# A change to a kernel

A Trainium2 kernel in raw Bass. Each change is traced through the code before it is run; then its result is given, and at the end why.

## The inputs

From the reference program:

~~~python
D_MODEL = 1024
BATCH = 1
SEQ = 256
DEPTH = 2
HEAD_DIM = 64
N_MOBA_HEADS = D_MODEL // (2 * HEAD_DIM)
N_DSA_HEADS = D_MODEL // (2 * HEAD_DIM)
MOBA_WIDTH = N_MOBA_HEADS * HEAD_DIM
DSA_WIDTH = N_DSA_HEADS * HEAD_DIM
MIX_WIDTH = MOBA_WIDTH + DSA_WIDTH
ROPE_THETA = 500000.0
ROPE_DIM = HEAD_DIM // 4
MOBA_BLOCK = 256
MOBA_TOPK = 3
MOBA_Q_CHUNK = 32
N_IDX_HEADS = 8
IDX_DIM = 64
DSA_TOPK = 256
DSA_Q_CHUNK = 64
D_FF = 2816
CONV_WIDTH = 3
NORM_EPS = 1e-6
N_MOD = 6
PROJ_WIDTH = 3 * MOBA_WIDTH + 3 * DSA_WIDTH + N_IDX_HEADS * IDX_DIM + IDX_DIM + N_IDX_HEADS
D_MIX = D_MODEL
S5_WIDTH = D_MIX // 2
S5_GROUP_CH = 16
S5_GROUPS = S5_WIDTH // S5_GROUP_CH
S5_STATE = 64
S5_CHUNK = 128
GLA_WIDTH = D_MIX - S5_WIDTH
GLA_HEADS = 4
GLA_DK = GLA_WIDTH // 2
GLA_HEAD_K = GLA_DK // GLA_HEADS
GLA_HEAD_V = GLA_WIDTH // GLA_HEADS
GLA_GATE_RANK = 16
GLA_GATE_TAU = 16.0
GLA_CHUNK = 64
IN_COLS = S5_WIDTH + 2 * GLA_DK + 2 * GLA_WIDTH + GLA_GATE_RANK
N_EXPERTS = 8
def setup_inputs(seed=0):
    out = dict(first_inputs(seed))
    for name, value in second_inputs(seed + 1).items():
        if name != "x":
            out[name + "_2"] = value
    return out
def setup_inputs(seed=0):
    import zlib
    import numpy as np
    out = dict(_drawn_inputs(seed))
    spreads = {}
    factors = {'g_post_mix': 3.225,
     'g_pre_ffn': 2.961,
     'b_conv': 3.409,
     'g_post_ffn': 4.053,
     'mod_b_2': 3.206,
     's5_lam_re_2': 64.0,
     's5_lam_im_2': 33.832,
     's5_log_dt_2': 35.912,
     's5_b_re_2': 35.408,
     's5_b_im_2': 54.616,
     's5_c_re_2': 43.696,
     's5_c_im_2': 38.544,
     's5_b_glu_2': 64.0,
     'gla_b_alpha_2': 8.0,
     'gla_head_gain_2': 5.808,
     'ln_mix_b_2': 2.721,
     'moe_b_router_2': 5.621,
     'ln_ffn_b_2': 2.839}
    for name, (base, spread) in spreads.items():
        noise = np.random.default_rng([zlib.crc32(name.encode()), seed]).standard_normal(out[name].shape)
        drawn = base * np.exp(spread * noise) if base else spread * noise
        out[name] = jnp.asarray(drawn.astype(out[name].dtype))
    for name, factor in factors.items():
        out[name] = (out[name] * factor).astype(out[name].dtype)
    return out
~~~

## The kernel

This version passes the check below. Parts that the changes do not touch are left out, as marked.

~~~python
import math
import numpy as np
import concourse.bass as bass
from concourse import mybir
F32 = mybir.dt.float32
F32R = mybir.dt.float32r
U8 = mybir.dt.uint8
ALU = mybir.AluOpType
ACT = mybir.ActivationFunctionType
AX = mybir.AxisListType
P = 128
D = 1024
S = 256
NT = S // P
KD = D // P
LAYERS = 4
NMOD = 6
HD = 64
NH = 8
ROPE = HD // 4
TOPK = S // 4
PROJ1 = 3 * NH * HD * 2 + 8 * 64 + 64 + 8
# ... lines 23 to 25 left out
CW = 256
ADA = NMOD * D // CW
AT = ADA - 1
ADA_MIX = 14
# ... lines 30 to 32 left out
REGION = 20224
SLOT = KD * CW
# ... lines 35 to 51 left out
GROUPS = FF[3] // MW
CAP = P
OVER = 32
# ... lines 55 to 63 left out
STEP = {what: j for j, what in enumerate(TURN)}
# ... lines 65 to 90 left out
    key = np.arange(S)
# ... lines 92 to 116 left out
        self.count, self.at, self.owner = {}, {}, {}
    def of(self, engine):
        return Done(self, engine)
    def until(self, *event):
        return self.sems[event[0]], self.known[event]
# ... lines 122 to 127 left out
        self.signals, self.engine, self.last = signals, engine, None
    def begin(self):
        self.before = dict(self.signals.count)
# ... lines 131 to 137 left out
        s.at[event] = s.count[name]
# ... lines 139 to 146 left out
        s.at[event] = s.count[name]
# ... lines 148 to 208 left out
def program(nc, A, out, sems, known):
    sig = Signals(sems, known)
    until, within = sig.until, sig.within
# ... lines 212 to 217 left out
    def split(ap):
        return bass.AP(parts[ap.tensor.name], ap.offset, ap.ap)
    def whole(ap):
        return split(ap).bitcast(F32)
    plan = chunk_plan()
    where = {key: i for i, (key, _) in enumerate(plan)}
    x = sb("x", NT * D).rearrange("p (t d) -> p t d", t=NT)
    xn = sb_split("xn", NT * D).rearrange("p (t d) -> p t d", t=NT)
    hT = sb_split("hT", KD * S).rearrange("p (k s) -> p k s", k=KD)
    ring = sb_split("ring", SLOTS * SLOT)
    mod_gate = sb("mod_gate", 3 * D).rearrange("p (m d) -> p m d", m=3)
# ... lines 229 to 235 left out
    rows = sb("rows", 2 * D).rearrange("p (m d) -> p m d", m=2)
    ffn_rows = sb_split("ffn_rows", 8 * S)
    hf = ffn_rows[:, 0:4 * S].rearrange("p (b s) -> p b s", b=4)
    ffn_tmp = ffn_rows[:, 4 * S:8 * S].rearrange("p (b s) -> p b s", b=4)
# ... lines 240 to 245 left out
    before = sb("before_sb", NE * NE).rearrange("p (a b) -> p a b", a=NE)
# ... lines 247 to 261 left out
    region = sb_split("region", REGION)
    class Carve:
        def __init__(self, at=0):
            self.at = at
        def __call__(self, pattern, **sizes):
            n = math.prod(sizes.values())
            v = region[:, self.at:self.at + n]
            self.at += n
            assert self.at <= REGION, self.at
# ... lines 271 to 278 stand in the diff
    idx_acc = c1("", t=NT, s=S)
    idx_work = c1("", t=NT, s=S)
    dsa_mask = c1("", t=NT, s=S)
    rope_t = c1("", v=4, t=NT, h=16, f=8)
    top8 = c1("", t=NT, n=8)
    w_idx = c1("", t=NT, n=8)
    att_nm = c1("", u=12, h=4)
# ... lines 286 to 294 stand in the diff
    eC = c2("", j=16, s=S)
    eS = c2("", j=16, s=S)
    uT = c2("", c=4, s=S)
    gqT = c2("", c=2, s=S)
    gkT = c2("", c=2, s=S)
    aT = c2("", s=S)
# ... lines 301 to 310 left out
    h_states = [(h5[:, 0, 0], h5[:, 0, 1]), (h5[:, 1, 0], h5[:, 1, 1]),
                (ffn_rows[:, 1024:1536].rearrange("p (j s) -> p j s", j=2), ffn_rows[:, 1536:2048].rearrange("p (j s) -> p j s", j=2)),
# ... lines 313 to 320 left out
    w_hi = [low("", n=SLOT), low("", n=SLOT), high("", n=SLOT), high("", n=SLOT)]
# ... lines 322 to 329 left out
    scT = ffn_rows[:, 0:1024].rearrange("p (b j c i) -> p b j c i", b=2, j=2, c=2)
# ... lines 331 to 335 left out
    earlier = cm("", n=P)
# ... lines 337 to 366 left out
    psum = [nc.alloc_psum_tensor(f"bank{i}", [P, 512], F32)[:, :] for i in range(8)]
    bank_of = {}
# ... lines 369 to 372 left out
    def loaded(key, r=None, back=0):
        i = where[key]
        n, each = 16 * (i // SLOTS + 1), 16 * CHUNKS // SLOTS
        return sems[f"slot_loaded{i % SLOTS}"], n if r is None else r * each + n - back * each
# ... lines 377 to 382 left out
    def col(l, name, n=1, at=0):
        r = (PROW if l < 2 else PROW2)[name] + at
        b = 2 * l + r // P if l < 2 else 4 + l - 2
        return pcol[:, b, r % P:r % P + n]
# ... lines 387 to 391 left out
    def source(key, turn=None):
# ... lines 393 to 420 left out
    def chunk(key):
        _, k, n = source(key)
        return slot(key)[:, 0:k * n].rearrange("p (k n) -> p k n", k=k)
# ... lines 424 to 428 left out
        key = ("in", l, n)
        return in_hi[(PROJ_ORDER.index(n) - IN_WHOLE) % len(in_hi)].rearrange("p (k n) -> p k n", k=KD), chunk(key)
    def moe_parts(e, j):
        key = ("moe", 3, e, j)
# ... lines 433 to 437 left out
        return ("pe_used", "out", l, 3) if stage == "mix" else ("pe_used", "down", l, 0, ffn_groups(l) - 1)
# ... lines 439 to 446 left out
    with nc.Block() as block:
        @block.tensor
        def _(pe):
# ... lines 450 to 472 left out
            def ada_sum(l, part, q, first):
                key = ("ada", l, q)
                pe.wait_ge(*loaded(key))
# ... lines 476 to 480 left out
                m.then_inc(*done("pe_used", *key))
# ... lines 482 to 518 left out
            def hT_ready(l, stage):
                pe.wait_ge(*until("hT", l, stage, 2))
                pe.wait_ge(*until("hTd", l, stage, 3))
            def first_projections(l):
# ... lines 523 to 532 left out
                def hT_half(t):
                    pe.wait_ge(*until("hT", l, "t", t, 2))
                    pe.wait_ge(*until("hTd", l, "t", t, 3))
                def half(i, t):
                    n, o = first[i]
                    key = ("in", l, n)
                    pe.wait_ge(*loaded(key))
# ... lines 540 to 553 left out
            def in_tokens(l, n, among=None):
                key = ("in", l, n)
                pe.wait_ge(*loaded(key))
# ... lines 557 to 564 left out
            def in_tokens_split(l, n):
# ... lines 566 to 569 left out
                pe.wait_ge(*until("w_lo", "in", l, n))
                wh, w = in_part(l, n)
                o = bank(key, ("in_out", l, n)).rearrange("p (t n) -> p t n", t=NT)
                for t in range(NT):
                    ts = slice(t * P, (t + 1) * P)
# ... lines 575 to 577 left out
            def in_features(l, n, among, parts=(0, 1)):
# ... lines 579 to 582 left out
                if parts[0] == 0:
                    pe.wait_ge(*loaded(key))
# ... lines 585 to 616 left out
            def attention(l):
# ... lines 618 to 621 left out
                for u in range(len(UNITS1) + 2):
# ... lines 623 to 656 left out
                    if u >= 2:
                        g, t, n = UNITS1[u - 2]
                        heads = unit_heads(t, n)
                        if n == 0:
# ... lines 661 to 664 left out
                            bank_of[("o", l, g, t)] = b
                            o[g, t] = psum[b]
                        pe.wait_ge(*until("att_pT", l, u - 2))
                        for i, h in enumerate(heads):
                            for kb in range(t + 1):
                                at = (i * (t + 1) + kb) * P
                                vc = 1536 * g + 1024 + h * HD
                                m = nc.tensor.matmul(o[g, t][:, h * HD:(h + 1) * HD], att_pT[:, (u - 2) % 2, at:at + P],
                                                     proj[:, kb, vc:vc + HD], start=kb == 0, stop=kb == t)
# ... lines 674 to 676 left out
                pe.wait_ge(*until("oT_out", l, 1))
# ... lines 678 to 682 left out
                pe.wait_ge(*until("oT_out", l, 3))
            def o_transposes(l, g, among):
                for t in range(NT):
                    pe.wait_ge(*until("att_on", l, g, t))
                for b in (2 * g, 2 * g + 1):
                    transposes(("oT", l, b), ("oT_out", l, b),
                               [(i * S + t * P, xn[:, t, (2 * b + i) * P:(2 * b + i + 1) * P])
                                for i in range(2) for t in range(NT)], among)
# ... lines 691 to 707 stand in the diff
                    m.then_inc(*done("pe_used", "y", l, "mix"))
            def out_second(l):
                for n in (2, 3):
                    out_tokens(l, n, 0)
                if l < 2:
                    for n in (2, 3):
                        out_tokens(l, n, 1)
                    return
                for c in range(2):
                    for n in (2, 3):
                        pe.wait_ge(*loaded(("out", l, n)))
                        for k in range(2):
                            m = nc.tensor.matmul(y_tiles[2 + c], hT[:, 2 * n + k, P:2 * P], chunk(("out", l, n))[:, k, c * 512:(c + 1) * 512],
                                                 start=False, stop=n + k == 4, skip_group_check=True)
                        if c:
                            m.then_inc(*done("pe_used", "out", l, n))
                    if c == 0:
                        m.then_inc(*done("pe_tile", "y", l, "mix"))
            def product(o, a_hi, a_lo, b_hi, b_lo, start, stop):
                nc.tensor.matmul(o, split(a_hi), split(b_hi), start=start, stop=False, skip_group_check=True)
                nc.tensor.matmul(o, split(a_lo), split(b_hi), start=False, stop=False, skip_group_check=True)
                return nc.tensor.matmul(o, split(a_hi), split(b_lo), start=False, stop=stop, skip_group_check=True)
            def ffn(l):
                tiles = [None] * 4
                up_banks = range(3)
                def up(g):
                    keys = [("up", l, 0, g, m) for m in (0, 1)]
                    for i in range(2):
                        o = bank(("up", l, 0, 2 * g + i), ("up_out", l, 0, 2 * g + i), up_banks)
                        for m, key in enumerate(keys):
                            if i == 0:
                                pe.wait_ge(*until("w_lo", *key))
                            w, wh = chunk(key), hi_part(key)
                            for k in range(KD):
                                sl = slice(i * P, (i + 1) * P)
                                if (g, m, i, k % 2) == (0, 0, 0, 0):
                                    pe.wait_ge(*until("hT_lo", l, k // 2))
                                last = product(o[:, m * S:(m + 1) * S], wh[:, k, sl], w[:, k, sl], hT_hi[:, k, :], hT[:, k, :],
# ... lines 746 to 748 left out
                            elif i == 1:
                                last.then_inc(*done("pe_used", "up", l, g))
                def down_part(f, t, cols=(0, 1)):
                    key = ("down", l, 0, f // 2)
                    w, wh = chunk(key), hi_part(key)
                    pe.wait_ge(*until("up_out", l, 0, f))
                    ts = slice(t * P, (t + 1) * P)
                    for c in cols:
                        cs = slice(c * 512, (c + 1) * 512)
# ... lines 758 to 760 left out
                def down(g):
# ... lines 762 to 766 left out
                    last.then_inc(*done("pe_used", "down", l, 0, g))
                def last_downs(gs):
                    for t, cols in ((0, (0, 1)), (1, (0,)), (1, (1,))) if l == 2 else ((0, (0, 1)), (1, (0, 1))):
                        for g in gs:
# ... lines 771 to 773 left out
                            if t and cols[-1]:
                                last.then_inc(*done("pe_used", "down", l, 0, g))
                            elif g == gs[-1]:
                                last.then_inc(*(done("pe_tile", "y", l, "ffn") if t else done("pe_used", "y", l, "ffn")))
# ... lines 778 to 799 left out
            def mixer_two(l):
# ... lines 801 to 805 left out
                norm_tiles(l, "mix", b_turned)
# ... lines 807 to 883 left out
                def glu(b):
                    key = ("glu", l)
                    pe.wait_ge(*loaded(key))
# ... lines 887 to 895 left out
                def late_tokens(t):
                    key = ("in", l, GLA_CHUNK)
                    pe.wait_ge(*loaded(key))
# ... lines 899 to 923 left out
                for n, half in enumerate(LEVELS):
# ... lines 925 to 927 left out
                    for t in range(NT):
                        for c in range(2):
                            for par in range(2):
                                r = 64 * par
                                at = c * S + t * P
                                kk = gK[r:r + 64, (n + 1) % 2, at:at + P] if half else gkT[r:r + 64, c, t * P:(t + 1) * P]
# ... lines 934 to 961 left out
            def route():
# ... lines 963 to 966 left out
                for b in range(4):
                    pe.wait_ge(*until("hTd" if b % 2 else "hT", 3, "ffn", b))
# ... lines 969 to 986 left out
            def mixture():
# ... lines 988 to 1005 left out
                def over_products(j, n, late=False):
# ... lines 1007 to 1009 left out
                    if not late:
                        pe.wait_ge(*loaded(("moe", 3, "wide", j), n, 1))
                    if what == "down":
                        if a == 0:
                            pe.wait_ge(*until("act_chain", "over_hT", g))
# ... lines 1015 to 1044 left out
                def body(e, r):
                    now, before_ = turn_waits(e, r)
                    wide = e == "wide"
                    for j, (what, g, a) in enumerate(TURN):
# ... lines 1049 to 1061 left out
                        if what == "down":
                            for i in range(2):
                                hs = slice((2 * a + i) * P, (2 * a + i + 1) * P)
                                for c in range(2):
                                    cs = slice(c * 512, (c + 1) * 512)
# ... lines 1067 to 1093 left out
                        if j + wide in Z_AT and before_:
                            i = Z_AT[j + wide]
                            if i == 0:
                                pe.wait_ge(*until("dve_chain", "over_x"))
                                pe.wait_ge(*until("act_chain", "over_spread"))
# ... lines 1099 to 1160 left out
            norm_tiles(0, "mix")
# ... lines 1162 to 1203 left out
        def _(sp):
# ... lines 1205 to 1208 left out
            for i, (key, _) in enumerate(plan[:body]):
# ... lines 1210 to 1212 left out
                sp.dma_start(chunk(key), src).then_inc(sems[f"slot_loaded{i % SLOTS}"], 16)
            sp.wait_ge(*until("turns"))
            n = sp.value_load(turns[0:1, 0:1], min_val=NE - 2, max_val=TURNS - 2)
            with sp.Fori(0, n) as r:
                turn = sp.value_load(turns[0:1, bass.ds(r + 1, 1)], min_val=0, max_val=NE - 1)
                for c in range(CHUNKS):
# ... lines 1219 to 1222 left out
                    sp.dma_start(chunk(key), src).then_inc(sems[f"slot_loaded{(body + c) % SLOTS}"], 16)
            turn = sp.value_load(turns[0:1, TURNS - 1:TURNS], min_val=0, max_val=NE - 1)
            for c in range(CHUNKS):
# ... lines 1226 to 1228 left out
                sp.dma_start(chunk(key), src).then_inc(sems[f"slot_loaded{(body + c) % SLOTS}"], 16)
# ... lines 1230 to 1235 left out
        def _(pool):
# ... lines 1237 to 1243 left out
            def table_step(l, k, h0):
# ... lines 1245 to 1256 left out
                nc.gpsimd.tensor_tensor(oc, oc, ta, ALU.subtract).then_inc(*done("pool_chain", l, k, h0, 4))
# ... lines 1258 to 1278 left out
            def mixture():
                def body(e, r):
                    now, _ = turn_waits(e, r)
                    for j in range(CHUNKS):
                        if by_pool(j):
# ... lines 1284 to 1287 left out
                            nc.gpsimd.tensor_tensor(split(w), w, whole(hi), ALU.subtract).then_inc(*done("moe_lo_pool", j, e))
# ... lines 1289 to 1296 left out
            def rotate(l, u):
# ... lines 1298 to 1310 left out
                nc.gpsimd.tensor_tensor(h[0], h[0], p5[:, 0], ALU.subtract).then_inc(*done("pool_chain", l, "r", u, 4))
# ... lines 1312 to 1337 left out
            for l in range(LAYERS):
# ... lines 1339 to 1343 left out
                else:
                    pool.wait_ge(*until("pe_used", "down", l - 1, 0, ffn_groups(l - 1) - 1))
# ... lines 1346 to 1365 left out
        def _(act):
# ... lines 1367 to 1370 left out
            def run(out_, in_, func, *event, **kw):
                return nc.scalar.activation(out_, in_, func, **kw).then_inc(*done(*event))
# ... lines 1373 to 1381 left out
            def norm_out(l, stage):
                act.wait_ge(*until("scales", l, stage))
                scale, shift = modulation(l, stage)
                for b in (0, 2):
                    p_ = tile("norm", l, stage, b)
                    for i in range(2):
                        k = 2 * b + i
                        name = ("hT", l, stage, b) if i else ("hT_half", l, stage, b)
                        run(hT[:, k, :], p_[:, i * S:(i + 1) * S], ACT.Identity, *name,
                            scale=scale[:, k:k + 1], bias=shift[:, k:k + 1])
            def norm_halves(l):
                act.wait_ge(*until("scales", l, "mix"))
                scale, shift = modulation(l, "mix")
                for t in range(NT):
                    for b in (0, 2):
                        act.wait_ge(*until("pe_tile", "norm_t", l, t, b))
                        p_ = psum[bank_of["norm", l, "mix", b]]
                        for i in range(2):
                            k = 2 * b + i
                            name = ("hT", l, "t", t, b) if i else ("hT_half", l, "mix", t, b)
                            run(hT[:, k, t * P:(t + 1) * P], p_[:, i * S + t * P:i * S + t * P + P], ACT.Identity, *name,
                                scale=scale[:, k:k + 1], bias=shift[:, k:k + 1])
            def norm_split(l):
                act.wait_ge(*until("scales", l, "ffn"))
                scale, shift = modulation(l, "ffn")
                def high_part(b):
                    run(split(hT_hi[:, 2 * b:2 * b + 2, :]), hT[:, 2 * b:2 * b + 2, :], ACT.Copy, "hT_hi", l, b)
                for b in (0, 2):
                    p_ = tile("norm", l, "ffn", b)
                    for i in range(2):
                        k = 2 * b + i
                        run(hT[:, k, :], p_[:, i * S:(i + 1) * S], ACT.Identity, "hT_half", l, "ffn", b, i,
                            scale=scale[:, k:k + 1], bias=shift[:, k:k + 1])
# ... lines 1415 to 1440 left out
            def in_leading(l, i):
                n = PROJ_ORDER[i]
                act.wait_ge(*loaded(("in", l, n)))
# ... lines 1444 to 1446 left out
                run(split(hi), w, ACT.Copy, "w_hi", "in", l, n)
# ... lines 1448 to 1453 left out
            def mixer_one(l):
# ... lines 1455 to 1463 left out
                act.wait_ge(*(until("hT", 1, "t", 1, 2) if l else until("hT", 0, "mix", 2)))
                for b in range(4):
                    run(split(hT_hi[:, 2 * b:2 * b + 2, :]), hT[:, 2 * b:2 * b + 2, :], ACT.Copy, "hT_hi", l, "in", b)
                for i, n in enumerate(PROJ_ORDER):
# ... lines 1468 to 1470 left out
                    if i == 4:
                        for j in range(2):
                            p_ = tile("qk", l, 0, "qi", j)
                            run(qk[:, 0, 2 * j:2 * j + 2, :].rearrange("p c s -> p (c s)"), p_, ACT.Copy, "qk_out", l, "qi", j)
                        p_ = tile("kiT", l)
                        run(kiT, p_[:, 0:S], ACT.Copy, "kiT_out", l)
                    if 6 <= i < 9:
                        for t, n2 in IDX_PAIRS[i - 6]:
# ... lines 1479 to 1482 left out
                            run(idx_r[:, order % 2, :], p_, ACT.Relu, "idx_relu", l, t, n2, scale=0.125)
                for b, name in ((1, "mq"), (2, "mk")):
                    for j in range(2):
                        p_ = tile("qk", l, b, name, j)
                        run(qk[:, b, 2 * j:2 * j + 2, :].rearrange("p c s -> p (c s)"), p_, ACT.Copy, "qk_out", l, name, j,
                            scale=0.125 if b == 1 else 1.0)
                def o_squares(g, t):
                    act.wait_ge(*until("att_o", l, g, t))
                    act.wait_ge(*done.prev())
                    run(junk[:, 0:512], xn[:, t, g * 512:(g + 1) * 512], ACT.Square, "o_ssq", l, g, t,
                        accum_out=stat[:, 16 + 2 * g + t:17 + 2 * g + t])
                def o_turned(bs):
                    for b in bs:
# ... lines 1496 to 1503 stand in the diff
                            for j in range(2):
                                p_ = tile("qk", l, b, name, j)
                                run(qk[:, b, 2 * j:2 * j + 2, :].rearrange("p c s -> p (c s)"), p_, ACT.Copy, "qk_out", l, name, j,
                                    scale=0.125 if b == 0 else 1.0)
                    act.wait_ge(*until("att_max", l, u))
                    if u >= 2:
                        act.wait_ge(*until("pe_tile", "pT", l, u - 2))
                    kn = (t + 1) * P
                    heads = unit_heads(t, n)
                    for i, h in enumerate(heads):
                        event = ("att_exp", l, u) if i == len(heads) - 1 else ("act_chain", l, "exp", u, i)
                        run(att_p[:, u % 2, i * kn:(i + 1) * kn], att_s[:, u % 2, i * kn:(i + 1) * kn], ACT.Exp, *event,
# ... lines 1516 to 1523 stand in the diff
                    p_ = tile("BT", l, r)
                    run(Bst[:, r].rearrange("p c n -> p (c n)"), p_, ACT.Copy, "bst", l, r)
                norm_out(l, "mix")
                feats = {8: aT[0:16, :], 0: uT[:, 0:2, :], 1: uT[:, 2:4, :], 2: gqT, 3: gkT}
                def features_out(n):
                    p_ = tile("in", l, n)
                    dst = feats[n] if n == 8 else feats[n].rearrange("p c s -> p (c s)")
                    run(dst, p_[0:16, 0:S] if n == 8 else p_, ACT.Copy, "in_out", l, n, scale=0.125 if n == 2 else 1.0)
# ... lines 1532 to 1534 left out
                run(gz[:, 1], gz[:, 1], ACT.Exp, "act_chain", l, "lse")
# ... lines 1536 to 1538 left out
                def token_out(n):
                    p_ = tile("in", l, n).rearrange("p (t n) -> p t n", t=NT)
                    run(vg[:, :, (n - 4) * CW:(n - 3) * CW], p_, ACT.Copy if n < 6 else ACT.Silu, "in_out", l, n)
# ... lines 1542 to 1545 left out
                def blocks(n):
                    h = LEVELS[n]
                    for par in range(2):
                        p_ = tile("lv", l, n, par).rearrange("p (a i) -> p a i", a=4)
                        o = scT[:, par].rearrange("p j c i -> p (j c) i")
                        for r in range(0, P, 2 * h):
                            last = r + 2 * h == P
                            run(o[r:r + h, :, r + h:r + 2 * h], p_[r:r + h, :, r + h:r + 2 * h], ACT.Copy,
                                *(("gla_blocks", l, n, par) if last else ("act_chain", l, "block", n, par, r)))
# ... lines 1555 to 1560 left out
                for m, half in enumerate([P] + LEVELS[:-1]):
                    act.wait_ge(*until("gla_d", l, half))
                    run(gD[:, m % 2, :], gD[:, m % 2, :], ACT.Exp, "gla_e", l, half, scale=1.0 / 16)
                    if m == 1:
                        gelu(1)
                        for par in range(2):
                            p_ = tile("off", l, par)
                            run(scO[:, par].rearrange("p c i -> p (c i)"), p_[:, 0:S], ACT.Copy, "gla_blocks", l, "off", par)
# ... lines 1569 to 1605 left out
            def mixture():
                def leading_part(e, r, j):
                    key = ("moe", 3, e, j)
                    now, before_ = turn_waits(e, r)
                    act.wait_ge(*loaded(key, r, int(e == "wide")))
# ... lines 1611 to 1616 left out
                def picked(e, r):
                    for b in range(2):
                        act.wait_ge(*(until("moe_picked", b, e) if r is None else within(r, 0, "moe_picked", b, e)))
                        for i in range(4):
                            k = 4 * b + i
                            run(xg[:, k, :], psum[2 + b][:, i * CAP:(i + 1) * CAP], ACT.Identity, "moe_xg", k, e,
                                scale=scale_col[:, 1, k:k + 1], bias=mod_col[:, 1, 24 + k:25 + k])
# ... lines 1624 to 1688 left out
            def leading(key):
                chunks = ffn_chunks(key[1])
                i = chunks.index(key)
                act.wait_ge(*loaded(key))
                if i >= len(w_hi):
                    act.wait_ge(*until(*chunk_used(chunks[i - len(w_hi)])))
# ... lines 1695 to 1713 left out
            def ffn(l):
                groups = ffn_groups(l)
                for g in range(groups):
# ... lines 1717 to 1721 left out
                    for f in (2 * g, 2 * g + 1):
                        p_ = tile("up", l, 0, f)
                        if l < 2:
                            if g:
                                act.wait_ge(*until("up_act", l, 0, f - 2))
                            run(ffn_tmp[:, f % 2, :], p_[:, 0:S], ACT.Identity, "tap", l, f,
                                scale=col(l, "w_conv", 1, 44 + f), bias=col(l, "b_conv", 1, f))
# ... lines 1729 to 1777 left out
            run(stat[:, 61:62], x[:, 0, 0:1], ACT.Copy, "param_rows")
            for b in range(2):
                p_ = tile("param", b)
                n = 512 if b == 0 else 256
                run(pcol[:, 4 * b:4 * b + n // P, :].rearrange("p n c -> p (n c)"), p_[:, 0:n], ACT.Copy, "pcol", b)
            for l in range(LAYERS):
                if l < 2:
# ... lines 1785 to 1790 stand in the diff
                    post_squares(l, "mix", 0)
                    post_squares(l, "mix", 1)
                    squares(l, "ffn", (0,))
                if l < 3:
                    leading(("up", l, 0, 0, 1))
# ... lines 1796 to 1801 left out
                if l == 3:
# ... lines 1803 to 1805 left out
                    for g in range(2):
                        run(router_out[32 * g:32 * g + NE, :], p_[32 * g:32 * g + NE, 0:S], ACT.Copy, "router_out", g)
# ... lines 1808 to 1818 left out
        def _(dve):
            done = sig_dve
            v = nc.vector
            def tile(*key):
                dve.wait_ge(*until("pe_tile", *key))
                return psum[bank_of[key]]
# ... lines 1825 to 1827 left out
            def link():
                chain[0] += 1
                return done("dve_chain", chain[0])
            def acc_out(l, part, last):
                dve.wait_ge(*until("pe_used", "ada", l, last))
                o = psum[bank_of["ada", l, part]][:, 0:CW]
                if part == "rest":
                    v.tensor_tensor(mod_acc, o, mod_acc, ALU.add).then_inc(*done("mod_acc", l, part))
                else:
                    v.tensor_copy(mod_acc, o).then_inc(*done("mod_acc", l, part))
            def columns_out(l, part, q0, q1):
                p_ = tile("columns", l, part)[:, 0:2 * ADA].rearrange("p (i q) -> p q i", i=2)
                bias = col(l, "b_ada" if l < 2 else "mod_b_2", 2 * (q1 - q0), 2 * q0).rearrange("p (q i) -> p q i", i=2)
# ... lines 1841 to 1854 left out
            def rstd(dst, src, scale, eps, *key):
                v.tensor_scalar(dst, src, scale, eps, ALU.mult, ALU.add).then_inc(*done("variance", *key))
                dve.wait_ge(*until("rstd", *key))
            def variance(dst, src, scale, eps, *key):
                v.tensor_scalar(dst, src, scale, eps, ALU.mult, ALU.add).then_inc(*done("variance", *key))
            def scales(l, stage):
# ... lines 1861 to 1864 left out
                if l < 2:
                    v.scalar_tensor_tensor(dst, s, 1.0, col(l, "g_pre_" + stage, 8), ALU.add, ALU.mult).then_inc(*done("scales", l, stage))
# ... lines 1867 to 1876 left out
            def rest(key):
                dve.wait_ge(*until("w_hi", *key))
                v.tensor_tensor(split(chunk(key)), chunk(key), whole(hi_part(key)), ALU.subtract).then_inc(*done("w_lo", *key))
# ... lines 1880 to 1886 left out
            def norm(l, stage):
                scale, shift = modulation(l, stage)
# ... lines 1889 to 1894 left out
            def norm_halves(l):
                scale, shift = modulation(l, "mix")
# ... lines 1897 to 1907 left out
            def norm_split(l):
                scale, shift = modulation(l, "ffn")
                def low_part(b):
                    dve.wait_ge(*until("hT_hi", l, b))
                    h = hT[:, 2 * b:2 * b + 2, :]
                    v.tensor_tensor(split(h), h, whole(hT_hi[:, 2 * b:2 * b + 2, :]), ALU.subtract).then_inc(*done("hT_lo", l, b))
# ... lines 1914 to 1921 left out
            def rope(l, c0, heads, *event):
                a = proj[:, :, c0:c0 + heads * HD].rearrange("p t (h d) -> p t h d", d=HD)
                x1, x2 = a[:, :, :, 0:8], a[:, :, :, 8:16]
                for t in range(NT):
# ... lines 1926 to 1934 left out
                    v.tensor_tensor(y1, ta, tb, ALU.subtract).then_inc(*link())
                    v.tensor_tensor(y2, tc, td, ALU.add).then_inc(*(done(*event) if t else link()))
            def in_low(l, n):
                dve.wait_ge(*until("w_hi", "in", l, n))
                hi, w = in_part(l, n)
                v.tensor_tensor(split(w), w, whole(hi), ALU.subtract).then_inc(*done("w_lo", "in", l, n))
# ... lines 1941 to 1973 left out
            def attention(l):
                n_units = len(UNITS1)
                def spread(g, t):
                    i = 2 * g + t
                    dve.wait_ge(*until("o_ssq", l, g, t))
                    variance(stat[:, 36 + i:37 + i], stat[:, 16 + i:17 + i], 1.0 / 512, 1e-6, l, "o", g, t)
                def finish(g, t):
                    i = 2 * g + t
# ... lines 1982 to 1987 stand in the diff
                        kn, nh = (t + 1) * P, 2 if t else 4
                        p_ = tile("sc", l, u)
                        if u >= 2:
                            dve.wait_ge(*until("att_exp", l, u - 2))
                        s = att_s[:, u % 2, :].rearrange("p (h k) -> p h k", h=nh)
                        mask = (dsa_mask if g else causal)[:, t, 0:kn].unsqueeze(1).broadcast_to([P, nh, kn])
# ... lines 1994 to 2010 left out
                    if u >= 2:
                        g, t, n = UNITS1[u - 2]
                        if n == (3 if t else 1):
                            dve.wait_ge(*until("pe_tile", "pv", l, u - 2))
                            v.reciprocal(att_ri[:, g, t, :], att_rs[:, g, t, :]).then_inc(*link())
                            after()
                            o = psum[bank_of["o", l, g, t]].rearrange("p (h d) -> p h d", d=HD)
                            v.tensor_tensor(xn[:, t, g * 512:(g + 1) * 512].rearrange("p (h d) -> p h d", d=HD), o,
                                            att_ri[:, g, t, :].unsqueeze(2).broadcast_to([P, NH, HD]), ALU.mult)\
                                .then_inc(*done("att_o", l, g, t))
                    if u in (6, 10, 12):
# ... lines 2022 to 2030 stand in the diff
                after()
                v.tensor_tensor(gate, gate, rows[:, 0, :], ALU.mult).then_inc(*link())
            def post_root(l, stage):
                gate = mod_gate[:, 0 if stage == "mix" else 1 + l % 2, :]
                nl, nstage = (l, "ffn") if stage == "mix" else (l + 1, "mix")
                def gated(t, c):
                    sl = slice(c * 512, (c + 1) * 512)
# ... lines 2038 to 2041 left out
                    v.tensor_tensor(xn[:, t, sl], psum[bank_of["y", l, stage, 2 * t + c]], gate[:, sl], ALU.mult)\
                        .then_inc(*(done("y_gated", l, stage, t, 1) if c else link()))
                def squared(t):
                    v.tensor_scalar(stat[:, 40 + t:41 + t], stat[:, 8 + 2 * t:9 + 2 * t], 1.0 / D, 1e-6, ALU.mult, ALU.add).then_inc(*link())
                    dve.wait_ge(*until("y_ssq", l, stage, 2 * t + 1))
                    after()
                    v.scalar_tensor_tensor(stat[:, 42 + t:43 + t], stat[:, 9 + 2 * t:10 + 2 * t], 1.0 / D, stat[:, 40 + t:41 + t],
# ... lines 2049 to 2070 left out
            def post_layer(l, stage):
                gate = mod_gate[:, 0 if stage == "mix" else 1 + l % 2, :]
                columns = ((56, 57, 58), (12, 13, 14))
                def gated(t, c):
                    i, sl = 2 * t + c, slice(c * 512, (c + 1) * 512)
                    dve.wait_ge(*until(*(("pe_tile", "y", l, stage) if (t, c) == (1, 0) else y_ready(l, stage, t))))
                    v.scalar_tensor_tensor(xn[:, t, sl], gate[:, sl], 1.0, psum[bank_of["y", l, stage, i]], ALU.add, ALU.mult)\
# ... lines 2078 to 2108 left out
            def last_norm(n):
# ... lines 2110 to 2125 left out
                for t, (mu, var, rs) in enumerate(columns):
                    v.scalar_tensor_tensor(xn[:, t, :], x[:, t, :], stat[:, mu:mu + 1], rows[:, 0, :], ALU.subtract, ALU.mult).then_inc(*link())
# ... lines 2128 to 2133 left out
            def mixture():
# ... lines 2135 to 2179 left out
                def other_places():
                    rest_ = wide[:, 1:NE - 1].unsqueeze(1).broadcast_to([P, NT, NE - 2])
                    for what, to in ((rank_of, place), (cb, weight)):
                        last_ = what[:, :, NE - 1:NE].broadcast_to([P, NT, NE - 2])
                        after()
                        v.tensor_tensor(mine[:, :, 1:NE - 1], last_, what[:, :, 1:NE - 1], ALU.subtract).then_inc(*link())
# ... lines 2186 to 2244 left out
                def y_low(now, e):
                    for c in range(2):
                        cs = slice(c * 512, (c + 1) * 512)
                        dve.wait_ge(*now("moe_y", c))
                        v.tensor_tensor(split(moe_y_lo[:, cs]), psum[6 + c], whole(moe_y[:, cs]), ALU.subtract).then_inc(*done("moe_y_lo", c, e))
                def x_part(e, r):
                    for b in range(2):
                        ks = slice(4 * b, 4 * b + 4)
                        dve.wait_ge(*(until("moe_xg_hi", b, e) if r is None else within(r, 0, "moe_xg_hi", b, e)))
                        v.tensor_tensor(split(xg[:, ks, :]), xg[:, ks, :], whole(xg_hi[:, ks, :]), ALU.subtract).then_inc(*done("moe_xg_lo", b, e))
                def low_part(j, e, now):
                    dve.wait_ge(*now("moe_hi", j))
                    hi, w = moe_parts(e, j)
                    v.tensor_tensor(split(w), w, whole(hi), ALU.subtract).then_inc(*done("moe_lo", j, e))
                def over_x_parts():
# ... lines 2260 to 2262 left out
                    scale = scale_col[:, 1, :].unsqueeze(2).broadcast_to([P, KD, OVER])
                    shift = mod_col[:, 1, 24:24 + KD].unsqueeze(2).broadcast_to([P, KD, OVER])
                    v.tensor_tensor(over_x, p_, scale, ALU.mult).then_inc(*link())
                    after()
                    v.tensor_tensor(over_x, over_x, shift, ALU.add).then_inc(*done("dve_chain", "over_x"))
                def over_product(g):
                    dve.wait_ge(*until("pe_tile", "over", STEP["up", g, 1]))
                    dve.wait_ge(*until("act_chain", "over_silu", g))
                    if g:
                        dve.wait_ge(*until("pe_tile", "over_turned", g - 1))
                    v.tensor_tensor(over_h, psum[2 + g % 2][:, P:2 * P], over_s, ALU.mult).then_inc(*done("dve_chain", "over_h", g))
                def body(e, r):
                    now, before_ = turn_waits(e, r)
                    wide_ = e == "wide"
                    product = {STEP["up", g, 1] + 2: g for g in range(GROUPS)}
# ... lines 2278 to 2349 left out
                for c, cs in enumerate(halves):
                    v.tensor_tensor(y_gated[:, cs], psum[6 + c], gate[:, cs], ALU.mult).then_inc(*done("post", 3, "ffn", "y", c))
                for c, cs in enumerate(halves):
                    dve.wait_ge(*until("moe_y_last", c))
                    v.tensor_tensor(split(moe_y_lo[:, cs]), y_gated[:, cs], whole(moe_y[:, cs]), ALU.subtract).then_inc(*done("moe_y_lo", c, "last"))
                dve.wait_ge(*until("pe_tile", "over_done"))
                for c, cs in enumerate(halves):
                    r = slice(64 * c, 64 * c + 64)
                    v.tensor_tensor(over_gated[r, :], psum[5][r, :], gate[r, cs], ALU.mult).then_inc(*done("post", 3, "ffn", "over_y", c))
                dve.wait_ge(*until("act_chain", "over_y"))
                v.tensor_tensor(split(over_y_lo), over_gated, whole(over_y), ALU.subtract).then_inc(*done("dve_chain", "over_y_lo"))
                last_norm(n)
            def ffn(l):
                def low_down(g):
                    key = ("down", l, 0, g)
                    dve.wait_ge(*until("w_hi", *key))
                    v.tensor_tensor(split(chunk(key)), chunk(key), whole(hi_part(key)), ALU.subtract).then_inc(*done("w_lo_down", l, g))
                groups = ffn_groups(l)
                for g in range(groups):
# ... lines 2369 to 2373 left out
                    for f in (2 * g, 2 * g + 1):
# ... lines 2375 to 2388 left out
                        v.tensor_copy(split(hf_hi[f % 4]), hf[:, f % 4, :]).then_inc(*link())
                        after()
                        v.tensor_tensor(split(hf[:, f % 4, :]), hf[:, f % 4, :], whole(hf_hi[f % 4]), ALU.subtract).then_inc(*done("up_out", l, 0, f))
# ... lines 2392 to 2409 left out
            def s5_params(l, half):
# ... lines 2411 to 2413 left out
                def ts(o, i, a, b, f, g=None):
# ... lines 2415 to 2477 left out
            def s5(l):
# ... lines 2479 to 2482 left out
                def c_parts():
# ... lines 2484 to 2490 left out
                    v.tensor_tensor(o0, o0, tmp, ALU.subtract).then_inc(*link())
# ... lines 2492 to 2495 left out
                    v.scalar_tensor_tensor(o1, o1, -1.0, tmp, ALU.mult, ALU.subtract).then_inc(*done("cst", l))
# ... lines 2497 to 2503 left out
                def gate_sums():
# ... lines 2505 to 2507 left out
                    v.scalar_tensor_tensor(z, gb.rearrange("p c s -> p (c s)"), 0.0, gz[:, 1].rearrange("p c s -> p (c s)"), ALU.min, ALU.subtract).then_inc(*link())
# ... lines 2509 to 2522 left out
                for u in range(8):
# ... lines 2524 to 2533 left out
                    v.tensor_tensor(re, w5[:, 1], re, ALU.subtract).then_inc(*link())
# ... lines 2535 to 2544 left out
                    if u in DVE_UNITS:
# ... lines 2546 to 2553 left out
                        v.tensor_tensor(h[0], h[0], im, ALU.subtract).then_inc(*link())
# ... lines 2555 to 2563 left out
            def gla(l, y_sum):
# ... lines 2565 to 2569 left out
                def factors(m):
# ... lines 2571 to 2574 left out
                    v.tensor_tensor(d[:, :, 0:h], mid, b[:, :, 0:h], ALU.subtract).then_inc(*link())
                    v.tensor_tensor(d[:, :, h:2 * h], b[:, :, h:2 * h], mid, ALU.subtract).then_inc(*done("gla_d", l, h))
# ... lines 2577 to 2622 left out
            def route():
# ... lines 2624 to 2633 left out
                v.tensor_tensor(sh, lg, m1[:, :, 0:1].broadcast_to([P, NT, NE]), ALU.subtract).then_inc(*done("moe_shift"))
# ... lines 2635 to 2674 left out
            for l in range(LAYERS):
# ... lines 2676 to 2681 left out
                if l < 2:
                    for i, n in enumerate(PROJ_ORDER):
                        if i == IN_WHOLE - 1:
                            dve.wait_ge(*until("pe_tile", "in", l, n))
                            for b in range(4):
                                dve.wait_ge(*until("hT_hi", l, "in", b))
                                h = hT[:, 2 * b:2 * b + 2, :]
                                v.tensor_tensor(split(h), h, whole(hT_hi[:, 2 * b:2 * b + 2, :]), ALU.subtract).then_inc(*done("hT_lo", l, "in", b))
                        if IN_WHOLE <= i + 2 < len(PROJ_ORDER):
                            in_low(l, PROJ_ORDER[i + 2])
                        if i == 2:
# ... lines 2693 to 2696 left out
                            v.tensor_scalar(w_idx, proj[:, :, WI:WI + 8], float(np.float32(8 ** -0.5)), None, ALU.mult).then_inc(*link())
# ... lines 2698 to 2775 left out
~~~

## The check

Each version is built for the chip and then run in the instruction-level simulator with its race detector on. The run must end, and the outputs must be finite and agree with the reference within bounds. A version can fail by a data race, a semaphore race, a deadlock, NaN or inf, wrong values, a read of memory that it has not written, or a refusal by the build. The simulator fills memory that was never written with NaN and refuses most reads of bytes that still belong to an earlier tile. The race detector takes semaphore waits and drains, with what follows from them, as order. Queue order serves between TensorE's matmuls and transposes, except in the row-tile case below; on another engine it does not order a compute instruction's write after an earlier compute instruction's read, whatever the distance. It also counts as data races, when nothing orders them, two engines on one PSUM bank and 32-partition quadrant, reads included; two matmuls from different row tiles of one tiling mode into one bank and quadrant; and two Pool instructions in which different Q7 cores both read or both write the same 16 partitions, the cores being counted from each operand's start partition. A wait on an engine's compute instruction covers its earlier compute instructions. Most reads of SBUF or PSUM bytes last written under another tensor's name are refused, padding included.

## Change 1, to the kernel above

~~~diff
--- before.py
+++ after.py
@@ -271,8 +271,11 @@
             names = " ".join(sizes)
             return v.rearrange(f"p ({names}) -> p {names}", **dict(list(sizes.items())[:-1])) if len(sizes) > 1 else v
     c1 = Carve()
-    proj = c1("", t=NT, n=PROJ1)
+    proj = c1("", t=NT, n=PROJ1 + 24)
+    c1("", n=16)
+    qk_at = c1.at
     qk = c1("", b=4, c=4, s=S)
+    idx_at = c1.at
     kiT = c1("", s=S)
     kidup = c1("", t=NT, n=P)
     idx_r = c1("", b=2, s=512)
@@ -286,9 +289,12 @@
     att_rs = c1("", g=2, t=NT, h=NH)
     att_ri = c1("", g=2, t=NT, h=NH)
     in_at = c1.at
+    rows_of = lambda at: region[:, at:at + SLOT].rearrange("p (k n) -> p k n", k=2)
+    out_hi = [rows_of(idx_at), rows_of(qk_at + 4 * S), proj[:, :, 0:D], proj[:, :, 1536:1536 + D]]
     att_s = c1("", b=2, s=512)
     att_p = c1("", b=2, s=512)
     att_pT = c1("", b=2, s=512)
+    oT_hi = [(att_s.rearrange("p b s -> p (b s)") if k >= KD // 2 else ffn_rows)[:, k % (KD // 2) * S:(k % (KD // 2) + 1) * S] for k in range(KD)]
     ci = Carve(in_at)
     in_hi = [ci("", n=SLOT), ci("", n=SLOT), ffn_rows]
     c2 = Carve()
@@ -691,17 +697,21 @@
             y_tiles = [None] * 4
             def out_tokens(l, n, t):
                 key = ("out", l, n)
-                pe.wait_ge(*loaded(key))
+                pe.wait_ge(*(until("w_lo", *key) if l < 2 else loaded(key)))
                 if n == 0:
                     for c in range(2):
                         i = 2 * t + c
                         y_tiles[i] = bank(("y", l, "mix", i), y_free(l, "mix", i), ((4, 6, 5, 7)[i],))
-                w = chunk(key)
+                w, ts = chunk(key), slice(t * P, (t + 1) * P)
                 for k in range(2):
                     kk = 2 * n + k
                     for c in range(2):
-                        m = nc.tensor.matmul(y_tiles[2 * t + c], hT[:, kk, t * P:(t + 1) * P], w[:, k, c * 512:(c + 1) * 512],
-                                             start=kk == 0, stop=kk == KD - 1, skip_group_check=True)
+                        cs = slice(c * 512, (c + 1) * 512)
+                        if l < 2:
+                            m = product(y_tiles[2 * t + c], oT_hi[kk][:, ts], hT[:, kk, ts], out_hi[n][:, k, cs], w[:, k, cs], kk == 0, kk == KD - 1)
+                        else:
+                            m = nc.tensor.matmul(y_tiles[2 * t + c], hT[:, kk, ts], w[:, k, cs],
+                                                 start=kk == 0, stop=kk == KD - 1, skip_group_check=True)
                 if t:
                     m.then_inc(*done("pe_used", *key))
                 elif n == 3:
@@ -1496,8 +1506,10 @@
                         p_ = tile("oT", l, b)
                         for i in range(2):
                             k = 2 * b + i
-                            name = ("oT_out", l, b) if i else ("act_chain", l, "oT", b)
-                            run(hT[:, k, :], p_[:, i * S:(i + 1) * S], ACT.Copy, *name, scale=col(l, "g_moba_out", 1, k))
+                            run(split(oT_hi[k]), p_[:, i * S:(i + 1) * S], ACT.Copy, "act_chain", l, "oT", k, scale=col(l, "g_moba_out", 1, k))
+                def out_leading(n):
+                    act.wait_ge(*loaded(("out", l, n)))
+                    run(split(out_hi[n]), chunk(("out", l, n)), ACT.Copy, "w_hi", "out", l, n)
                 for u, (g, t, n) in enumerate(UNITS1):
                     if g == 1 and (t, n) == (0, 0):
                         for b, name in ((0, "dq"), (3, "dk")):
@@ -1516,8 +1528,12 @@
                             bias=att_nm[:, u, i:i + 1], accum_out=att_rs[:, g, t, h:h + 1])
                     if u in (4, 8, 10):
                         o_squares(*{4: (0, 0), 8: (0, 1), 10: (1, 0)}[u])
+                out_leading(0)
                 o_turned((0, 1))
+                out_leading(1)
                 o_squares(1, 1)
+                out_leading(2)
+                out_leading(3)
                 o_turned((2, 3))
             def mixer_two(l):
                 for r in range(2):
@@ -1785,6 +1801,8 @@
                     mixer_one(l)
                 else:
                     mixer_two(l)
+                if l < 2:
+                    act.wait_ge(*until("pe_used", "out", l, 1))
                 if l < 3:
                     leading(("up", l, 0, 0, 0))
                 if l < 2:
@@ -1982,6 +2000,17 @@
                     dve.wait_ge(*until("rstd", l, "o", g, t))
                     o = xn[:, t, g * 512:(g + 1) * 512]
                     v.tensor_scalar(o, o, stat[:, 36 + i:37 + i], None, ALU.mult).then_inc(*done("att_on", l, g, t))
+                def out_low(n):
+                    dve.wait_ge(*until("w_hi", "out", l, n))
+                    w = chunk(("out", l, n))
+                    v.tensor_tensor(split(w), w, whole(out_hi[n]), ALU.subtract).then_inc(*done("w_lo", "out", l, n))
+                def o_low(b):
+                    p_ = psum[bank_of["oT", l, b]]
+                    dve.wait_ge(*until("act_chain", l, "oT", 2 * b + 1))
+                    for i in range(2):
+                        k = 2 * b + i
+                        v.scalar_tensor_tensor(split(hT[:, k, :]), p_[:, i * S:(i + 1) * S], col(l, "g_moba_out", 1, k), whole(oT_hi[k]),
+                                               ALU.mult, ALU.subtract).then_inc(*(done("oT_out", l, b) if i else link()))
                 for u in range(n_units + 2):
                     if u < n_units:
                         g, t, n = UNITS1[u]
@@ -2022,9 +2051,18 @@
                         spread(*{6: (0, 0), 10: (0, 1), 12: (1, 0)}[u])
                     if u in (7, 11, 13):
                         finish(*{7: (0, 0), 11: (0, 1), 13: (1, 0)}[u])
-                acc_out(l + 1, "mix", ADA_MIX - 1)
+                    if u == 12:
+                        out_low(0)
+                o_low(0)
+                o_low(1)
                 spread(1, 1)
                 finish(1, 1)
+                out_low(1)
+                acc_out(l + 1, "mix", ADA_MIX - 1)
+                out_low(2)
+                out_low(3)
+                o_low(2)
+                o_low(3)
             def post_gain(l, stage):
                 gate = mod_gate[:, 0 if stage == "mix" else 1 + l % 2, :]
                 dve.wait_ge(*until(f"rows_{stage}{l}", 0))
~~~

### Trace

1. Hunks in order.
- Carve c1: `proj` rows grow from 3656 to 3680 words, a 16-word pad follows; `qk_at`, `idx_at` recorded.
- `out_hi` (four [2,1024] views over idx scratch, qk blocks 1-2, proj columns 0:1024 and 1536:2560); `oT_hi` (k<4 on `ffn_rows`, k≥4 on `att_s`).
- PE `out_tokens`: for l<2 waits `w_lo` and uses `product`.
- ACT `o_turned` writes `split(oT_hi[k])`, event `act_chain`; new `out_leading`.
- ACT calls `out_leading(0..3)` after the unit loop.
- ACT waits `pe_used out l 1` before `leading(("up", l, 0, 0, 0))`.
- DVE `out_low`, `o_low`; `o_low` now signals `oT_out`.
- DVE tail reordered, `acc_out` moved after `out_low(1)`.

2. Offsets in words. PROJ1 = 3072+512+64+8 = 3656. proj 0..7360, pad to 7376 = `qk_at`. qk to 11472 = `idx_at`. kiT 256, kidup 256, idx_r 1024, idx_acc 512 (ends 13520), idx_work 512, dsa_mask 512, rope_t 1024, top8 16, w_idx 16, att_nm 48, att_rs 32, att_ri 32: `in_at` = 15712. att_s, att_p, att_pT end at 18784; the two `in_hi` slots end at 19808 ≤ REGION 20224. Both asserts hold.

3. Overlays. `out_hi[0]` = 11472..13520: kiT, kidup, idx_r, idx_acc exactly; dsa_mask untouched. `out_hi[1]` = 8400..10448: qk blocks 1, 2 (mq, mk). `out_hi[2]` covers group 0's q, k columns; `out_hi[3]` group 1's. The v columns are `vc = 1536*g + 1024 + h*HD`: 1024..1536 and 2560..3072, outside both. All are slices of `region` or `ffn_rows`, both `sb_split`; `split` and `whole` use the same `parts` tensor, so write and read names agree.

4. Unit order. Per group: t=0 has n=0,1; t=1 has n=0..3; 12 units, matching att_nm `u=12`. DVE att_o comes at u=3 (0,0), 7 (0,1), 9 (1,0), 13 (1,1). spread(1,0) at u=12, then `out_low(0)`; finish(1,0) at u=13.

5. Do ACT's new writes follow the last reads of the old contents? ACT's u=11 waits `att_max` 11, after DVE's wait on `pe_tile sc 11`. That covers all earlier PE reads of qk and proj q/k columns (the dq, dk transposes fed the scores), and earlier DVE reads of idx_acc. idx_r and kiT were written by ACT, read before. Closed for `out_hi`. `oT_hi[0..3]` on `ffn_rows`, which is `in_hi[2]`: PE read it in projections, earlier than score 11. Closed.

6. `oT_hi[4..7]` on `att_s`: ACT's own exps read att_s (u=10, 11), and queue order does not serve for write after read. `o_squares(1, 1)` precedes `o_turned((2, 3))` and holds `act.wait_ge(*done.prev())`; the previous instruction is `out_leading(1)`, later than all exps. That wait closes it.

7. Deadlock at `out_low(0)`? DVE u=12: att_o test for unit 10 (n=2) fails; spread(1,0) needs o_ssq from ACT u=10, which needs att_o at DVE u=9. Then `w_hi out 0` needs ACT past u=11 (att_max 11, DVE u=11) and `loaded(("out", l, 0))`. The slot load needs an earlier chunk consumed; if that chunk were released only by late PE work, a cycle would form. The plan and SLOTS are left out. Any DVE work feeding PE's unit 11 at u=12 sits before this point in the loop body.

8. Tail chain. ACT `o_turned((0, 1))` needs `pe_tile oT` 0, 1, from `o_transposes(l, 0)`, needing att_on (0,0), (0,1) at DVE u=7, 11. DVE `o_low(0)`, `o_low(1)` follow u=13, which needs `pe_tile pv 11`; the printed PE lines put the `oT_out 1` wait after the unit loop. ACT `out_leading(1)`, then `o_squares(1, 1)` needs att_o (1,1) at u=13, met. DVE spread, finish (rstd source left out), `out_low(1)`, `acc_out`, `out_low(2)`, `out_low(3)`, `o_low(2)`, `o_low(3)`. PE `out_tokens` n=0, 1 need `w_lo` 0, 1; `w_lo out 1` follows att_on (1,1) on DVE, which needs nothing from PE past pv 11. No cycle there.

9. Slot cycle for chunks 2, 3. ACT `out_leading(2)`, `(3)` need both loaded before `o_turned((2, 3))`, hence before `oT_out 3`. Earlier PE waited `oT_out 3` first and `loaded` 2, 3 later. Slots are released by `pe_used out` at t=1. `out_second` handles n=2, 3 for both t, so n=0, 1 finish both t before; if that is before the `oT_out 3` wait, even a two-slot reuse resolves. `acc_out` needs `pe_used ada l+1 13`; it formerly preceded finish(1,1), so PE issues it before needing att_on (1,1). Lines 678-682 are left out; the printed lines show no cycle.

10. PSUM banks of oT. ACT reads bank b in two copies, events k=2b, 2b+1; DVE waits `act_chain oT 2b+1` before reading it, so the two engines never overlap. The bank's release event `oT_out l b` now comes from DVE's i=1 instruction, after both readers. PE reuse waits through `bank`. Closed. DVE knows PE's write through ACT's `tile` wait.

11. `o_low` writes `hT[:, k, :]` on DVE. Prior readers: PE projections (covered through ACT's tile wait on later PE work), ACT `hT_hi` copies, DVE's own `hT_lo`, followed by many `after()` waits on later DVE instructions. Ordered. Operands: PSUM in0, pointer scalar in pcol, SBUF in1 as F32, all at partition 0; one PSUM tensor input, output in SBUF. Legal. `out_low` has the form of `rest`: it overwrites w after ACT's read, through `w_hi`.

12. PE reads. `oT_hi`, `hT` follow `oT_out` 1 or 3; DVE is in order and a wait on b=1 covers b=0. `out_hi[n]`, `w` follow `w_lo`. `product` gives start only to the first matmul of kk=0, each y tile in its own bank (4,6,5,7); N=512. `out_hi[2][:, k, cs]` is a unit-step row. Values: hi·hi + lo·hi + hi·lo, with hi+lo = p·g.

13. Later overwrites. `w_hi = [low, low, high, high]`, carve left out. `leading(up 0,0,0)` now waits `pe_used out l 1`, covering reads of `out_hi[0]`, `[1]`. If w_hi[0] lay over proj or att_s, PE's n=2, 3 reads would be unordered; the choice of event fits it lying over idx or qk, but that is unseen. `leading(up 0,0,1)` follows `post_squares(l, "mix", 1)`, after `pe_used out 3`. `hT_hi` and `hf` writes follow the norm, after all y matmuls.

14. Semaphores. `w_lo` and `w_hi` are incremented by one engine each, as before; `oT_out` moves to DVE. For l≥2 `mixer_two` may signal `oT_out` from ACT; the name-to-semaphore mapping is left out, and the layers are ordered far apart.

15. Weighing. No printed line yields a fault. Open points are unseen: slot order (7, 9), w_hi[0]'s place (13), semaphore ownership (14). The riskiest new access is ACT's write of `oT_hi[4..7]` over `att_s`, closed by `act.wait_ge(*done.prev())` in `o_squares(1, 1)`. A pass is expected; a race on w_hi[0] is the next likeliest.

Verdict before the run: it passes the check (chance of passing: 66 in 100).

### Result

The version passed the check. It also gave the right result on a Trainium2 chip.

## Why change 1 passed

A near version failed with a data race:

~~~text
PsumBankConflict: PSUM bank conflict (core 0): DVE READ(bank4) and the earlier Activation READ(bank4) both use PSUM bank 4, partitions 0-31, and nothing orders them: the earlier instruction is Activation instruction #143 and engine DVE is only synchronized with Activation instructions through #142.
Prior Instruction I-13765 : ACT Activation out=[dt.float32r@ffn_rows_part_52_set+256:[[2048, 128], [1, 256]]] in=[dt.float32@bank4_set+256:[[512, 128], [1, 256]], 0, dt.float32@pcol_set+57:[[768, 128], [1, 1]], 0] func=ActivationFunctionType.Copy  update:S[act_chain]++1
[cut]
~~~

From that version to this one:

~~~diff
--- before.py
+++ after.py
@@ -2007,7 +2007,7 @@
                 def o_low(b):
                     p_ = psum[bank_of["oT", l, b]]
+                    dve.wait_ge(*until("act_chain", l, "oT", 2 * b + 1))
                     for i in range(2):
                         k = 2 * b + i
-                        dve.wait_ge(*until("act_chain", l, "oT", k))
                         v.scalar_tensor_tensor(split(hT[:, k, :]), p_[:, i * S:(i + 1) * S], col(l, "g_moba_out", 1, k), whole(oT_hi[k]),
                                                ALU.mult, ALU.subtract).then_inc(*(done("oT_out", l, b) if i else link()))
~~~

The change gives each `oT` PSUM bank a second reading engine. ScalarE copies the bank's two column halves into `oT_hi[k]`, k = 2b and 2b+1, and VectorE's new `o_low` reads the same bank. The rule comes from the Trainium skill, "PSUM — Partial Sum Buffer", and the check counts it too: two engines on one bank and quadrant collide, read against read included, even on disjoint columns.

The line that keeps it right is `dve.wait_ge(*until("act_chain", l, "oT", 2 * b + 1))`, placed before the loop. It waits for ScalarE's second and last read of that bank, and so covers the first.

The near version waited on `"oT", k` inside the loop. At i=0 it waited only for k = 2b and then read columns 0:256, while ScalarE could still be reading columns 256:512. The message fits this. The prior instruction reads `bank4_set+256` and writes `ffn_rows_part_52_set+256`, which is `oT_hi[1]` (b=0, i=1). VectorE was synchronized "through #142", one short of #143. The VectorE instruction is cut from the message and is likely `o_low(0)` at i=0. On the chip the skill gives `PSUM_COLLISION` and wrong read data for such an overlap (not run for the near version). In the kernel before the change, the printed lines show only ScalarE reading these banks, in `o_turned`.

The trace in hindsight. Step 10 decided it: it quoted the wait on `act_chain oT 2b+1` and closed the bank conflict that the near version hit. Step 15 named the write over `att_s` as riskiest; the near run points to the bank instead. The offsets recount: 7376, 11472, 13520, 15712, 18784, 19808.

Steps 7, 9, 13 and 14 rested on left-out lines: slot order, the place of `w_hi[0]`, semaphore ownership. Step 4 inferred the order of `UNITS1`, and step 6 assumed what `done.prev()` returns, neither printed. The pass settles that this build has no slot deadlock, no detected race on `w_hi[0]` and no semaphore race.

To carry over. When a change adds a second engine reading a PSUM bank that another engine reads in several instructions, check that its first read waits for the other engine's last access to that bank and quadrant, or that the accesses it does not wait for are themselves ordered after its reads. A wait on the instruction that handled the same columns is not enough.
